# A change to a kernel

A Trainium2 kernel in raw Bass. Each change is traced through the code before it is run; then its result is given, and at the end why.

## The inputs

From the reference program:

~~~python
D_MODEL = 1024
BATCH = 1
SEQ = 256
DEPTH = 2
CHUNK = 64
N_MIXERS = 2
N_SSD_LAYERS = (DEPTH + 1) // 2
N_ATTN_LAYERS = DEPTH // 2
EPS = 1e-6
SSD_EXPAND = 2
SSD_D_INNER = SSD_EXPAND * D_MODEL
SSD_HEAD_DIM = 64
SSD_HEADS = SSD_D_INNER // SSD_HEAD_DIM
SSD_GROUPS = 4
SSD_HEADS_PER_GROUP = SSD_HEADS // SSD_GROUPS
SSD_STATE = 128
SSD_CONV = 4
SSD_CONV_CH = SSD_D_INNER + 2 * SSD_GROUPS * SSD_STATE
SSD_IN = SSD_D_INNER + SSD_CONV_CH + SSD_HEADS
ATTN_HEADS = 8
ATTN_HEAD_DIM = D_MODEL // ATTN_HEADS // 2
ATTN_V_DIM = 2 * ATTN_HEAD_DIM
ATTN_IN = 3 * D_MODEL
ROPE_THETA = 500000.0
ROPE_DIM = ATTN_HEAD_DIM // 4
Q_BLOCK = 128
D_FF = 2816
FFN_CONV = 3
N_A = DEPTH // 2
N_B = DEPTH - N_A
MEM_LEN = 256
MEM_HEADS = 4
MEM_HEAD_DIM = D_MODEL // 8
MEM_WIDTH = MEM_HEADS * MEM_HEAD_DIM
CONV_DIM = D_MODEL
CONV_WIDTH = 3
FOX_HEADS = 8
FOX_HEAD_DIM = D_MODEL // FOX_HEADS
FOX_WIDTH = FOX_HEADS * FOX_HEAD_DIM
D_FF_2 = ((8 * D_MODEL // 3 + 255) // 256) * 256
def setup_inputs(seed=0):
    out = dict(first_inputs(seed))
    for name, value in second_inputs(seed + 1).items():
        if name != "x":
            out[name + "_2"] = value
    return out
def setup_inputs(seed=0):
    import zlib
    import numpy as np
    out = dict(_drawn_inputs(seed))
    spreads = {}
    factors = {'ssd_conv_b': 2.775,
     'attn_q_norm_g': 2.885,
     'attn_k_norm_g': 2.957,
     'attn_lk1': 3.189,
     'attn_lk2': 5.004,
     'attn_subln_g': 3.048,
     'ffn_conv_b': 3.653,
     'ffn_norm_2': 4.304,
     'mix_norm_2': 2.909,
     'mem_norm_2': 8.0,
     'kv_norm_2': 8.0,
     'final_norm_2': 2.731}
    for name, (base, spread) in spreads.items():
        noise = np.random.default_rng([zlib.crc32(name.encode()), seed]).standard_normal(out[name].shape)
        drawn = base * np.exp(spread * noise) if base else spread * noise
        out[name] = __import__('jax').numpy.asarray(drawn.astype(out[name].dtype))
    for name, factor in factors.items():
        out[name] = (out[name] * factor).astype(out[name].dtype)
    return out
~~~

## The kernel

This version passes the check below. Parts that the changes do not touch are left out, as marked.

~~~python
import math
from contextlib import ExitStack, contextmanager
import numpy as np
import concourse.bass as bass
from concourse import mybir
F32 = mybir.dt.float32
F32R = mybir.dt.float32r
I32 = mybir.dt.int32
ACT = mybir.ActivationFunctionType
ALU = mybir.AluOpType
AX_X = mybir.AxisListType.X
P = 128
T = 256
TH = T // P
D = 1024
DK = D // P
# ... lines 17 to 37 left out
SSD_INNER, SSD_GROUPS, SSD_STATE, SSD_HEADS, SSD_HD, SSD_TAPS = 2048, 4, 128, 32, 64, 4
# ... lines 39 to 43 left out
SSD_XBC = SSD_INNER + 2 * SSD_GROUPS * SSD_STATE
FF = 2816
FT = FF // P
FU = FT // 2
ATT_HEADS, ATT_HD = 8, 64
# ... lines 49 to 59 left out
        self.sem, self.n, self.step, self.loop, self.per = sem, start, step, None, 0
    def value(self, ahead=0):
        v = (self.n + ahead) * self.step
        return v if self.loop is None else v + self.loop * (self.per * self.step)
    def plus(self):
        self.n += 1
        return self.step
    def next(self, n=1):
        self.n += n
        return self.value()
# ... lines 70 to 74 left out
        self.eng, self.sem, self.all = eng, sem, {}
# ... lines 76 to 146 left out
def build_program(nc, A, out):
    with ExitStack() as ctx:
# ... lines 149 to 171 left out
        ident = sb("ident", [P, P])
        ones = sb("ones", [P, P])
# ... lines 174 to 186 left out
        S = sb("scratch", [P, 7168])
# ... lines 188 to 196 left out
        ps = ctx.enter_context(nc.psum_tensor("ps", [P, 8, 512], F32))
        STAT, FFN_STAT = 7, 3
        mem_squares, mem_partial = proj[:, 24:32, :], proj[:, 32, :]
        squares = scr(0, DK, T)
        partial = scr(2048, T)
# ... lines 202 to 227 left out
        sp = [scr(5632 + 64 * i, TH, 32) for i in range(8)]
# ... lines 229 to 245 left out
        out_tok = scr(2304, TH, D)
        gained = proj[:, 0:DK, :]
        row_store = nc.dram_tensor("ssd_decay_rows", (SSD_HEADS, T), F32, kind="Internal").ap()
        key_store = nc.dram_tensor("fox_key_rows", (FOX_HEADS, T), F32, kind="Internal").ap()
        OUT = out.rearrange("b (a p) n -> p (b a) n", p=P)
# ... lines 251 to 256 left out
        def bank(b, n=2):
# ... lines 258 to 267 left out
        def vcol(name, i):
            return vec[:, bass.ds(COL[name] + i, 1)]
# ... lines 270 to 301 left out
        def _(sp_eng):
            sp = sp_eng
            c = Counts(sp, sem)
            final_ready = c("final_ready")
            second_ready = c("second_ready")
            lo_split = c("lo_split", -RING)
            stored = c("stored", step=16)
# ... lines 309 to 379 left out
            for kind, name, idx, first, n in STREAM:
# ... lines 381 to 421 left out
                for j in range(peeled + trips * RING, n):
                    if swaps and j >= swaps[0]:
                        swap_rows(j - swaps[0] + swaps[1])
# ... lines 425 to 435 stand in the diff
            made = Counts(pool, sem)("pool_made")
            def fill(view, value):
                pool.wait_ge(made.sem, made.value())
# ... lines 439 to 443 left out
            fill(ident[:], 0.0)
            select(ident[:], [[-1, P]], 0, 1, 1.0)
            for m, v in ((ones, 1.0), (upper, 1.0), (half_ones, 0.0),
# ... lines 447 to 462 left out
            pool.wait_ge(sem("turned"), TURNED_BEFORE_DIFF)
# ... lines 464 to 466 left out
        def _(pe):
# ... lines 468 to 470 left out
            bank_summed = c("bank_summed")
# ... lines 472 to 506 left out
            shifted = c("shifted")
            setup_read = c("setup_read")
            small_done = c("small_done")
# ... lines 510 to 515 stand in the diff
            stat_done = c("stat_done")
            state_done = c("state_done")
            x_dec_ready = c("x_dec_ready")
            x_taken = c("x_taken")
# ... lines 520 to 523 left out
            sums_ready = c("sums_ready")
            turned = c("turned")
# ... lines 526 to 531 left out
            def up_unit(first=False, ks=range(DK), b=None, reused=True, split=True, by_token=False, freed=None):
# ... lines 533 to 541 left out
                for k in ks:
                    if first:
                        pe.wait_ge(h_ready.sem, h_ready.next())
                    for a in range(2):
                        o = ps[:, 4 + s if b is None else b, a * T:(a + 1) * T]
                        if by_token:
                            tok = slice(a * P, (a + 1) * P)
                            mm(o, h_hi[:, k, tok], wh[:, k, :], start=(k == 0 and a == 0), stop=False,
                               skip_group_check=True)
                            mm(o, h_hi[:, k, tok], wl[:, k, :], start=False, stop=False, skip_group_check=True)
                            last = mm(o, h_lo[:, k, tok], wh[:, k, :], start=False, stop=(k == DK - 1),
                                      skip_group_check=True)
                            continue
                        hi, lo = wh[:, k, a * P:(a + 1) * P], wl[:, k, a * P:(a + 1) * P]
                        mm(o, hi, h_hi[:, k, :], start=(k == 0 and a == 0), stop=False, skip_group_check=True)
                        mm(o, hi, h_lo[:, k, :], start=False, stop=False, skip_group_check=True)
                        last = mm(o, lo, h_hi[:, k, :], start=False, stop=(k == DK - 1), skip_group_check=True)
# ... lines 559 to 563 left out
            def wide_unit(b, first=False, ks=range(DK), reused=False):
# ... lines 565 to 572 left out
                for k in ks:
                    if first:
                        pe.wait_ge(h_ready.sem, h_ready.next())
                    for a in range(2):
                        mm(ps[:, b + a, :], wh[:, k, a * P:(a + 1) * P], h[:, k, :, :].rearrange("p c t -> p (c t)"),
                           start=(k == 0), stop=False, skip_group_check=True)
                        last = mm(ps[:, b + a, 0:T], wl[:, k, a * P:(a + 1) * P], h_hi[:, k, :],
                                  start=False, stop=(k == DK - 1), skip_group_check=True)
                if ks[-1] == DK - 1:
                    last.then_inc(su_done.sem, su_done.plus())
                    slot[0] = (s + 1) % RING
            def woven(n, bank_of=lambda j: None):
                def step(t):
                    if t < 2 * n:
                        up_unit(ks=range(t % 2 * DK // 2, (t % 2 + 1) * DK // 2), b=bank_of(t // 2))
                return step
            def down_unit(first=False, last=False, ms=range(DK), begin=True, end=True):
                s = slot[0]
                if begin:
                    pe.wait_ge(lo_split.sem, lo_split.next())
                    pe.wait_ge(hid_ready.sem, hid_ready.next())
                wh = w_hi[:, s, :].rearrange("p (k n) -> p k n", k=2)
                wl = w_lo[:, s, :].rearrange("p (k n) -> p k n", k=2)
                for m in ms:
                    o = ps[:, m // 2, (m % 2) * T:(m % 2 + 1) * T]
                    for k in range(2):
                        hi, lo = wh[:, k, m * P:(m + 1) * P], wl[:, k, m * P:(m + 1) * P]
                        mm(o, hi, act_hi[:, s, k, :], start=(first and k == 0 and m % 2 == 0), stop=False,
                           skip_group_check=True)
                        mm(o, hi, act_lo[:, s, k, :], start=False, stop=False, skip_group_check=True)
                        ins = mm(o, lo, act_hi[:, s, k, :], start=False, stop=(k == 1), skip_group_check=True)
                    if last and m % 2:
                        ins.then_inc(bank_summed.sem, bank_summed.plus())
                if end:
                    if not last:
                        ins.then_inc(su_done.sem, su_done.plus())
                    slot[0] = (s + 1) % RING
            def norm_sum(squares_sum=partial, b=STAT, columns=False):
                pe.wait_ge(sums_ready.sem, sums_ready.next())
                if columns:
                    for a in range(TH):
                        mm(ps[:, b, T + a:T + a + 1], squares_sum[:, a * P:(a + 1) * P], ones[:, 0:1],
                           start=True, stop=True)
                mm(ps[:, b, 0:T], ones[:], squares_sum, start=True,
                   stop=True).then_inc(stat_done.sem, stat_done.plus())
# ... lines 618 to 625 left out
            def second_up(squares_sum=partial, b=None, columns=False):
# ... lines 627 to 633 left out
            def downs(n):
                down_unit(first=True)
                trips = (n - 2) // RING if n >= 2 + 2 * RING else 0
                if trips:
                    with c.repeat(trips, {lo_split: RING, hid_ready: RING, su_done: RING}):
                        for _ in range(RING):
                            down_unit()
                for _ in range(n - 2 - RING * trips):
                    down_unit()
                down_unit(last=True)
            def ffn(stats=True, third=lambda: None, before_last_bank=None):
                wide_unit(4, first=True)
                if stats:
                    wide_unit(6, ks=range(DK // 2))
                    norm_sum(b=FFN_STAT)
                    wide_unit(6, ks=range(DK // 2, DK))
                else:
                    turn_small(FOX_HEADS, FFN_STAT)
                    wide_unit(6)
                wide_unit(0)
                third()
                wide_unit(6, reused=True)
                pe.wait_ge(evacuated.sem, evacuated.value(-1))
                if before_last_bank:
                    down_unit(first=True, ms=range(DK - 2), end=False)
                    before_last_bank()
                    down_unit(first=True, ms=range(DK - 2, DK), begin=False)
                else:
                    down_unit(first=True)
                with c.repeat(FU - 4, {lo_split: 3, evacuated: 2, su_done: 3, hid_ready: 1}):
                    wide_unit(4, reused=True)
                    wide_unit(6, reused=True)
                    down_unit()
                for _ in range(2):
                    wide_unit(4, reused=True)
                    wide_unit(6, reused=True)
                down_unit()
                down_unit()
                down_unit(last=True)
            def conv_ffn():
                def pair(b):
                    for a in range(2):
                        pe.wait_ge(evacuated.sem, evacuated.value(-3))
                        up_unit(b=b + a, reused=False)
                up_unit(first=True, b=4, reused=False)
# ... lines 679 to 684 left out
                down_unit(first=True)
                with c.repeat((FU - 3) // 2 - 1, {lo_split: 6, evacuated: 4, su_done: 6, hid_ready: 2}):
                    for b in (4, 6):
                        pair(b)
                        down_unit()
                pair(4)
                down_unit()
                pair(6)
                pair(4)
                for j in range(3):
                    down_unit(last=(j == 2))
            def turn_tiles(b, blocks):
                for j, t in enumerate(blocks):
                    last = nc.tensor.transpose(ps[:, b, j * P:(j + 1) * P], t, ident[:])
                last.then_inc(turned.sem, turned.plus())
            def turn_input(tok, banks=range(4)):
                for b in banks:
                    turn_tiles(b, [tok[:, a, (2 * b + j) * P:(2 * b + j + 1) * P]
                                   for j in range(2) for a in range(TH)])
            def small_product(n):
                pe.wait_ge(small_ready.sem, small_ready.next())
                o = ps[0:n, STAT, 0:T]
# ... lines 707 to 711 left out
            def turn_small(n, b=STAT, total=small_sum):
                pe.wait_ge(small_normed.sem, small_normed.next())
                for a in range(TH):
                    last = nc.tensor.transpose(ps[:, b, T + 32 * a:T + 32 * a + n],
                                               total[0:n, a * P:(a + 1) * P], ident[0:n, 0:n])
# ... lines 717 to 745 left out
            def ssd_pairs():
                def heads_out(p):
# ... lines 748 to 755 left out
                    for q in range(2):
                        h, m = (2 * p + q) % 8, seg[p % 4][:, q, :]
                        o = ps[64 * q:64 * q + 64, y_bank(p), :]
                        mm(o[:, P:T], x_tok[g % 2][1][:, h, :], m[:, P:T], start=False, stop=True,
                           skip_group_check=True)
                        last = mm(o[:, 0:P], x_tok[g % 2][0][:, h, :], m[:, 0:P], start=False, stop=True,
                                  skip_group_check=True)
# ... lines 763 to 881 left out
            nc.tensor.transpose(ps[:, 4, 0:FIRST_GAINS], vrows[0:FIRST_GAINS, 0:P],
                                ident[0:FIRST_GAINS, 0:FIRST_GAINS]).then_inc(turned.sem, turned.plus())
# ... lines 884 to 951 left out
            def o_sum(i):
                pe.wait_ge(o_squares.sem, o_squares.next())
                mm(ps[:, 6, :], ones[:], flat(o_sq[i]), start=True, stop=True).then_inc(o_summed.sem, o_summed.plus())
# ... lines 955 to 989 left out
            def gate_sums():
# ... lines 991 to 993 left out
                mm(ps[0:8, b, P:T], log_f[:, 0, :], ones[:], start=True, stop=False)
                mm(ps[0:8, b, P:T], log_f[:, 1, :], upper[:], start=False, stop=True)
                mm(ps[:, b, T:T + 8], upper[:], log_f[:, 0, :], start=True, stop=True)
                mm(ps[:, b, T + 8:T + 16], ones[:], log_f[:, 0, :], start=True, stop=False)
# ... lines 998 to 1001 left out
            ffn(stats=False, third=gate_sums, before_last_bank=gate_sums_read)
# ... lines 1003 to 1010 left out
            def out_quarter(i, q):
# ... lines 1012 to 1015 left out
                down_unit(first=(i == 0), ms=range(6 - 2 * q, 8 - 2 * q), begin=(q == 0), end=(q == 3))
# ... lines 1017 to 1020 left out
                    quarter = t - len(JOINT_UPS)
                    out_quarter(quarter // 4, quarter % 4)
            softmax_attention(("mem1", "fox"), joint_step)
            for q in range(1, 4):
                out_quarter(3, q)
# ... lines 1026 to 1039 stand in the diff
            c = Counts(act, sem)
            act_hi_made = c("act_hi_made")
            low_copied = c("low_copied")
            conv_base = c("conv_base")
# ... lines 1044 to 1053 left out
            second_ready = c("second_ready")
# ... lines 1055 to 1103 left out
            squares_made = c("squares_made")
            stat_done = c("stat_done")
# ... lines 1106 to 1110 left out
            turned = c("turned")
            x_ready = c("x_ready")
# ... lines 1113 to 1115 left out
            def split_part(part):
# ... lines 1117 to 1119 left out
                ins = f(w_hi[:, s, half], raw[:, s, half], ACT.Copy)
                if part:
                    ins.then_inc(hi_split.sem, hi_split.plus())
                    unit[0] += 1
                    slot[0] = (s + 1) % RING
            def split(s):
                act.wait_ge(landed[s].sem, landed[s].next())
                f(w_hi[:, s, :], raw[:, s, :], ACT.Copy).then_inc(hi_split.sem, hi_split.plus())
# ... lines 1128 to 1170 left out
            def inverse_root(dst, src, scale):
                f(dst, src, ACT.Ln, bias=eps_col, scale=scale).then_inc(step.sem, step.plus())
# ... lines 1173 to 1177 left out
            def copy_low(w, b):
                f(f_in[:, w, :, :], low_part(b), ACT.Copy).then_inc(low_copied.sem, low_copied.plus())
            def norm(gain, g0, again=False, h=True, stats=True, renew=True, src=x, sq=squares, ahead=False,
                     wide=True, columns=None):
                for b in range(4):
                    if not again:
                        act.wait_ge(x_ready.sem, x_ready.next())
                    for k in (2 * b, 2 * b + 1):
                        if h:
                            f(h_hi[:, k, :], src[:, k, :], ACT.Copy,
                              scale=vcol(gain, g0 + k)).then_inc(h_hi_made.sem, h_hi_made.plus())
                if stats:
                    f(sq, src[:], ACT.Square).then_inc(squares_made.sem, squares_made.plus())
# ... lines 1191 to 1199 left out
                if stats:
                    logs_and_exps()
                    act.wait_ge(stat_done.sem, stat_done.next())
                    inverse_root(rstd[:], ps[:, FFN_STAT if ahead else STAT, 0:T], 1.0 / D).then_inc(rstd_ready.sem, rstd_ready.plus())
                    if columns:
                        root_columns(columns)
            def feed(src, j, s):
                f(act_hi[:, s, :, :], src[:, 2 * j:2 * j + 2, :],
                  ACT.Copy).then_inc(act_hi_made.sem, act_hi_made.plus())
# ... lines 1209 to 1223 left out
            def ffn(conv=None, ahead=True):
                def tap_and_bias(w, tile):
                    columns()
                    for a in range(2):
                        last = f(f_out[:, w, a, :], f_in[:, w, a, :], ACT.Identity,
                                 scale=vcol("ffn_conv_w", conv * 6 * FT + 4 * FT + a + tile),
# ... lines 1230 to 1255 left out
                def give(s):
                    act.wait_ge(hidden_ready.sem, hidden_ready.next())
                    f(act_hi[:, s, :, :], hidden, ACT.Copy).then_inc(act_hi_made.sem, act_hi_made.plus())
# ... lines 1259 to 1285 left out
            def softmax_attention(kinds, between=lambda n: None):
# ... lines 1287 to 1303 left out
                def copy_turned(n):
# ... lines 1305 to 1307 left out
                    f(probs_t[n % 2][:, 0:nk], ps[:, turned_bank(kind), 0:nk],
                      ACT.Copy).then_inc(probs_copied.sem, probs_copied.plus())
                def copy_out(n):
                    kind, h, _ = steps[n]
                    act.wait_ge(out_done.sem, out_done.next())
                    f(proj[:, attention(kind)[2] + h, :], ps[:, 7, 0:T], ACT.Copy).then_inc(out_read.sem, out_read.plus())
# ... lines 1314 to 1326 left out
            def softplus(sp=sp):
# ... lines 1328 to 1331 left out
                f(sp[2], sp[1], ACT.Exp, scale=-1.0).then_inc(sp_exp.sem, sp_exp.plus())
# ... lines 1333 to 1348 left out
            def conv_xbc(j, s):
# ... lines 1350 to 1354 left out
                for a in range(2):
                    last = f(o[:, a, :], conv_in[:, a, :], ACT.Identity,
                             scale=vcol("ssd_conv_w", j * 2 + (3 * SSD_XBC // P + a)),
# ... lines 1358 to 1366 left out
            def take_input(b):
                if b >= 2:
                    act.wait_ge(turned.sem, b + 2)
                    f(x[:, 2 * b:2 * b + 2, :], bank(b), ACT.Copy).then_inc(x_ready.sem, 1)
                act.wait_ge(x_ready.sem, x_ready.next())
                for k in (2 * b, 2 * b + 1):
                    f(h_hi[:, k, :], x[:, k, :], ACT.Copy,
                      scale=vcol("norm_mix_g", k)).then_inc(h_hi_made.sem, h_hi_made.plus())
# ... lines 1375 to 1386 left out
            f(squares, x[:], ACT.Square).then_inc(squares_made.sem, squares_made.plus())
            split(2)
            small_weights()
            act.wait_ge(stat_done.sem, stat_done.next())
            inverse_root(rstd[:], ps[:, STAT, 0:T], 1.0 / D).then_inc(rstd_ready.sem, rstd_ready.plus())
# ... lines 1392 to 1408 left out
            def take_x(g, a, b):
                act.wait_ge(turned.sem, TURNED_BEFORE_X + 2 * g + a + 1)
                f(flat(x_tok[g % 2][a]), ps[:, b, :], ACT.Copy).then_inc(x_taken.sem, x_taken.plus())
            def state_copy(g, b):
                act.wait_ge(state_done.sem, state_done.next())
                f(state[g % 2], ps[:, b, :], ACT.Copy).then_inc(state_ready.sem, state_ready.plus())
# ... lines 1415 to 1444 left out
            def group_square(g):
                act.wait_ge(gated.sem, gated.next(4))
                f(group_squares[g], proj[:, 16 + 4 * g:20 + 4 * g, :],
                  ACT.Square).then_inc(y_squares.sem, y_squares.plus())
            def group_root(g):
                rs = group_rs[g % 3]
                act.wait_ge(group_sum.sem, group_sum.next())
                f(rs, ps[:, 5, 0:T], ACT.Ln, bias=eps_col,
                  scale=1.0 / (SSD_INNER // SSD_GROUPS)).then_inc(step.sem, step.plus())
                act.wait_ge(step.sem, step.value())
                f(rs, rs, ACT.Exp, scale=-0.5).then_inc(group_rstd.sem, group_rstd.plus())
# ... lines 1456 to 1504 left out
            def qk_square(j):
                f(qk_sq[j % 3], proj[:, 2 * j:2 * j + 2, :], ACT.Square).then_inc(qk_squares.sem, qk_squares.plus())
            def qk_root(j):
                act.wait_ge(qk_summed.sem, qk_summed.next())
                f(flat(qk_rn[j % 3]), ps[:, j % 2, :], ACT.Ln, bias=eps_col,
                  scale=1.0 / ATT_HD).then_inc(qk_logs.sem, qk_logs.plus())
                act.wait_ge(qk_logs.sem, qk_logs.value())
                f(qk_rn[j % 3], qk_rn[j % 3], ACT.Exp, scale=-0.5).then_inc(qk_rstd.sem, qk_rstd.plus())
            def part_queries(j):
                act.wait_ge(qk_rotated.sem, qk_rotated.next())
                q = proj[:, 2 * j:2 * j + 2, :]
                f(second_q[j], q, ACT.Copy, scale=halves[:, 1:2]).then_inc(step.sem, step.plus())
                act.wait_ge(step.sem, step.value())
                f(q, q, ACT.Copy, scale=halves[:, 0:1]).then_inc(q_parted.sem, q_parted.plus())
            for n in range(11):
                one_unit(late=skip)
                if n == 2:
                    act.wait_ge(trig_in.sem, trig_in.next())
                    f(sin[:], scr(5632, T), ACT.Sin).then_inc(step.sem, step.plus())
                    f(cos[:], scr(5632, T), ACT.Sin, scale=0.5).then_inc(half_sin.sem, half_sin.plus())
# ... lines 1525 to 1533 left out
                if n == 1:
                    f(mem_squares, mem_raw[:], ACT.Square).then_inc(squares_made.sem, squares_made.plus())
            half_h_read = c("half_h_read")
            act.wait_ge(half_h_read.sem, half_h_read.next())
            for k in range(DK):
                if k == DK // 2:
                    act.wait_ge(su_done.sem, su_done.next())
                f(h_hi[:, k, :], mem_raw[:, k, :], ACT.Copy,
                  scale=vcol("mem_norm_2", k)).then_inc(h_hi_made.sem, h_hi_made.plus())
            split_next()
            skip(11, 0)
            act.wait_ge(stat_done.sem, stat_done.next())
            inverse_root(rstd[:], ps[:, STAT, 0:T], 1.0 / D).then_inc(rstd_ready.sem, rstd_ready.plus())
            root_columns(VALUE_COLUMNS[1])
            heads_out, out_slot = proj[:, 24:32, :], (slot[0] + 8) % RING
            def o_square(i):
                act.wait_ge(out_read.sem, out_read.value())
                f(o_sq[i], proj[:, 24 + 2 * i:26 + 2 * i, :], ACT.Square).then_inc(o_squares.sem, o_squares.plus())
# ... lines 1552 to 1602 left out
            ffn()
# ... lines 1604 to 1608 left out
            f(small_hi[:, :, 0:FOX_HEADS], small_raw[:, :, 0:FOX_HEADS],
              ACT.Copy).then_inc(small_hi_made.sem, small_hi_made.plus())
            units(8, late=skip, evacuated=1)
            act.wait_ge(small_done.sem, small_done.next(2))
            norm("ffn_norm_2", 2 * DK, again=True, stats=False, renew=None)
            softplus()
            ffn(ahead=False)
# ... lines 1616 to 1636 left out
            softmax_attention(("mem1", "fox"), joint_step)
            for _ in range(2):
                act.wait_ge(su_done.sem, su_done.next())
                split_next()
# ... lines 1641 to 1656 stand in the diff
            tt, stt, ts = v.tensor_tensor, v.scalar_tensor_tensor, v.tensor_scalar
            c = Counts(dve, sem)
            bank_summed = c("bank_summed")
            cb_read = c("cb_read")
# ... lines 1661 to 1673 left out
            decay_rate = c("decay_rate")
            decay_ready = c("decay_ready")
            evacuated = c("evacuated")
# ... lines 1677 to 1683 stand in the diff
            gated = c("gated")
            gated_input = c("gated_input")
            group_rstd = c("group_rstd")
# ... lines 1687 to 1735 left out
            squares_made = c("squares_made")
            step = c("vec_step")
            su_done = c("su_done")
            sums_ready = c("sums_ready")
            trig_in = c("trig_in")
            turned = c("turned")
            x_ready = c("x_ready")
# ... lines 1743 to 1748 left out
            def split_part(part):
# ... lines 1750 to 1752 left out
                ins = tt(w_lo[:, s, half], raw[:, s, half], f32(w_hi[:, s, half]), ALU.subtract)
                if part:
                    ins.then_inc(lo_split.sem, lo_split.plus())
# ... lines 1756 to 1793 left out
            def merge(w, b):
                dve.wait_ge(low_copied.sem, low_copied.next())
                tt(f_in[:, w, :, :], main_part(b), f_in[:, w, :, :], ALU.add).then_inc(step.sem, step.plus())
            def evacuate_narrow(w, b):
                tt(f_in[:, w, :, :], bank(b), rows(rstd[:], 2), ALU.mult).then_inc(evacuated.sem, evacuated.plus())
            def scale(w):
# ... lines 1800 to 1813 left out
            def residual(scale=1.0):
                def take(b):
                    dve.wait_ge(bank_summed.sem, bank_summed.next())
                    t = x[:, 2 * b:2 * b + 2, :]
                    stt(t, bank(b), scale, t, ALU.mult, ALU.add).then_inc(x_ready.sem, x_ready.plus())
                return take
            def add_chunks(sq, total):
                for half in (4, 2):
                    tt(sq[:, 0:half, :], sq[:, 0:half, :], sq[:, half:2 * half, :],
                       ALU.add).then_inc(step.sem, step.plus())
                    dve.wait_ge(step.sem, step.value())
                tt(total, sq[:, 0, :], sq[:, 1, :], ALU.add).then_inc(sums_ready.sem, sums_ready.plus())
            def norm(gain, g0, take=None, stats=True, renew=True, src=x, sq=squares, total=partial,
# ... lines 1827 to 1837 left out
                if stats:
                    dve.wait_ge(squares_made.sem, squares_made.next())
# ... lines 1840 to 1872 left out
            def ffn(conv=None, ahead=True, third=lambda: None):
                first = (slot[0] - ahead) % RING
                def taps(w, tile):
                    dve.wait_ge(conv_base.sem, conv_base.next())
                    for d in (1, 2):
                        for a in range(2):
# ... lines 1879 to 1881 left out
                            ins = stt(o, f_in[:, w, a, 0:T - d],
                                      vcol("ffn_conv_w", conv * 6 * FT + (2 - d) * 2 * FT + a + tile), o,
                                      ALU.mult, ALU.add)
                            if d == 1:
                                ins.then_inc(step.sem, step.plus())
# ... lines 1887 to 1949 left out
            def copy_values(dst, b0):
                for i, d in enumerate(dst):
                    dve.wait_ge(turned.sem, turned.next())
# ... lines 1953 to 1957 left out
            def softplus(negate, bias, n, b=STAT, sp=sp):
                dve.wait_ge(small_turned.sem, small_turned.next())
                o = ps[:, b, T:T + 64].rearrange("p (a n) -> p a n", a=TH)[:, :, 0:n]
                tt(sp[0][:, :, 0:n], o, rows(bias, TH), ALU.add).then_inc(step.sem, step.plus())
# ... lines 1962 to 1965 left out
                ts(sp[3], sp[2], 1.0, None, ALU.add).then_inc(sp_one.sem, sp_one.plus())
                dve.wait_ge(sp_one.sem, sp_one.value())
                ts(sp[5], sp[3], -1.0, None, ALU.add).then_inc(step.sem, step.plus())
                dve.wait_ge(step.sem, step.value())
                ts(sp[6], sp[5], 0.0, None, ALU.is_equal).then_inc(step.sem, step.plus())
                dve.wait_ge(step.sem, step.value())
                tt(sp[5], sp[5], sp[6], ALU.add).then_inc(step.sem, step.plus())
# ... lines 1973 to 2079 left out
            def conv_xbc(j, s, renew):
# ... lines 2081 to 2087 left out
                for d in (1, 2, 3):
                    for a in range(2):
# ... lines 2090 to 2092 left out
                        ins = stt(o, conv_in[:, a, 0:T - d],
# ... lines 2094 to 2121 left out
            def take_b():
# ... lines 2123 to 2125 left out
                for a in range(TH):
                    ins = tt(cb[:, :, a, :], bank(1 + a, 4), rows(upper[:], 4), ALU.mult)
# ... lines 2128 to 2138 left out
            def segments(p):
# ... lines 2140 to 2142 left out
                for q in range(2):
                    ins = tt(seg[p % 4][:, q, :].rearrange("p (a t) -> p a t", a=TH),
# ... lines 2145 to 2189 left out
            def take_y(p):
# ... lines 2191 to 2194 left out
                stt(t, t, heads[:, 3, p:p + 1], ps[:, y_bank(p), 0:T], ALU.mult,
                    ALU.add).then_inc(y_read.sem, y_read.plus())
# ... lines 2197 to 2202 left out
            def norm_tiles(i):
                if i % 2 == 0:
                    dve.wait_ge(group_rstd.sem, group_rstd.next())
                for t in (2 * i, 2 * i + 1):
                    ins = stt(proj[:, 16 + t, :], proj[:, 16 + t, :], vcol("ssd_norm_g", t), group_rs[i // 2 % 3],
                              ALU.mult, ALU.mult)
                ins.then_inc(source_ready.sem, source_ready.plus())
# ... lines 2210 to 2256 left out
            for b in range(4):
                dve.wait_ge(turned.sem, turned.next())
# ... lines 2259 to 2264 left out
            ts(ang, ang, freq_col, None, ALU.mult).then_inc(step.sem, step.plus())
            dve.wait_ge(step.sem, step.value())
            ts(turns, ang, 1.0 / (2 * math.pi), ROUND, ALU.mult, ALU.add).then_inc(step.sem, step.plus())
            dve.wait_ge(step.sem, step.value())
            ts(turns, turns, -ROUND, None, ALU.add).then_inc(step.sem, step.plus())
            dve.wait_ge(step.sem, step.value())
            stt(ang, turns, -TWO_PI_HI, ang, ALU.mult, ALU.add).then_inc(step.sem, step.plus())
            dve.wait_ge(step.sem, step.value())
            stt(ang, turns, -TWO_PI_LO, ang, ALU.mult, ALU.add).then_inc(step.sem, step.plus())
            dve.wait_ge(step.sem, step.value())
            ts(ang, ang, 3.1415925, -3.1415925, ALU.min, ALU.max).then_inc(trig_in.sem, trig_in.plus())
            lam = scr(6656, 4, 64)
            for i in range(2):
                tt(lam[:, 2 * i, :], lam[:, 2 * i, :], lam[:, 2 * i + 1, :], ALU.mult).then_inc(step.sem, step.plus())
                dve.wait_ge(step.sem, step.value())
                v.tensor_reduce(cols[:, 6 + i:7 + i], lam[:, 2 * i, :], AX_X,
                                ALU.add).then_inc(lam_in.sem, lam_in.plus())
            one_unit(to_proj(0), 2)
            dve.wait_ge(squares_made.sem, squares_made.next())
            add_chunks(mem_squares, mem_partial)
            def finish_tables():
# ... lines 2286 to 2288 left out
                ts(cos[:], cos[:], -2.0, 1.0, ALU.mult, ALU.add).then_inc(step.sem, step.plus())
# ... lines 2290 to 2292 left out
                ts(lam_col, lam_col, -LAMBDA_INIT, None, ALU.add).then_inc(step.sem, step.plus())
                ts(subln_col, vcol("attn_subln_g", 0), 1.0 - LAMBDA_INIT, None, ALU.mult).then_inc(step.sem, step.plus())
# ... lines 2295 to 2299 left out
            def rotate_pair(j, parts=range(3)):
# ... lines 2301 to 2309 left out
                if 2 in parts:
                    dve.wait_ge(step.sem, step.value())
                    tt(t, qk_a, qk_b, ALU.add).then_inc(qk_rotated.sem, qk_rotated.plus())
# ... lines 2313 to 2342 left out
            def norm_heads(i):
                dve.wait_ge(o_rstd.sem, o_rstd.next())
                o = proj[:, 24 + 2 * i:26 + 2 * i, :]
                stt(o, o, subln_col, o_rs[i], ALU.mult, ALU.mult).then_inc(source_ready.sem, source_ready.plus())
# ... lines 2347 to 2380 left out
            for d in (1, 2):
                for k in range(DK):
                    o = proj[:, 28 + k, d:T]
                    stt(o, proj[:, 8 + k, 0:T - d], vcol("a_conv_w_2", (2 - d) * DK + k), o,
                        ALU.mult, ALU.add).then_inc(step.sem, step.plus())
# ... lines 2386 to 2411 left out
            ts(log_f, sp[7][:, :, 0:FOX_HEADS], -1.0, None, ALU.mult).then_inc(log_f_ready.sem, log_f_ready.plus())
            def read_gate_sums():
                dve.wait_ge(cum_f_done.sem, cum_f_done.next())
                v.tensor_copy(cum_f, ps[:, FFN_STAT, T:T + 16].rearrange("p (a h) -> p a h", a=TH))
                ts(neg_cum[0:FOX_HEADS, :], ps[0:FOX_HEADS, FFN_STAT, 0:T], -1.0, None,
                   ALU.mult).then_inc(cum_f_read.sem, cum_f_read.plus())
            ffn(ahead=False, third=read_gate_sums)
# ... lines 2419 to 2423 left out
            def mask_keys(i):
                rows_of = key_rows[i // 2]
                if i % 2:
                    tt(rows_of[:, :, P:T], rows_of[:, :, P:T], rows(causal_mask[:, P:T], 4),
                       ALU.add).then_inc(step.sem, step.plus())
                else:
                    tt(first_rows[:, 2 * i:2 * i + 4, :], rows_of[:, :, 0:P], rows(causal_mask[:, P:T], 4),
                       ALU.add).then_inc(step.sem, step.plus())
# ... lines 2432 to 2449 left out
            dve.wait_ge(su_done.sem, su_done.next())
            split_next()
            dve.wait_ge(su_done.sem, su_done.next())
# ... lines 2453 to 2470 stand in the diff
    import concourse.bacc as _bacc
    from concourse import mybir as _mybir
    from concourse.bass_utils import run_bass_kernel_spmd as _run
    nc = _bacc.Bacc("TRN2", target_bir_lowering=False, num_devices=1)
    arrays, args = {}, {}
    for name, value in inputs.items():
# ... lines 2477 to 2484 left out
~~~

## The check

Each version is built for the chip and then run in the instruction-level simulator with its race detector on. The run must end, and the outputs must be finite and agree with the reference within bounds. A version can fail by a data race, a semaphore race, a deadlock, NaN or inf, wrong values, a read of memory that it has not written, or a refusal by the build. The simulator fills memory that was never written with NaN and refuses most reads of bytes that still belong to an earlier tile. The race detector takes semaphore waits and drains, with what follows from them, as order. Queue order serves between TensorE's matmuls and transposes, except in the row-tile case below; on another engine it does not order a compute instruction's write after an earlier compute instruction's read, whatever the distance. It also counts as data races, when nothing orders them, two engines on one PSUM bank and 32-partition quadrant, reads included; two matmuls from different row tiles of one tiling mode into one bank and quadrant; and two Pool instructions in which different Q7 cores both read or both write the same 16 partitions, the cores being counted from each operand's start partition. A wait on an engine's compute instruction covers its earlier compute instructions. Most reads of SBUF or PSUM bytes last written under another tensor's name are refused, padding included.

## Change 1, to the kernel above

~~~diff
--- before.py
+++ after.py
@@ -425,11 +425,13 @@
                     load_unit(first + j, (u + j) % RING)
                 u += n
             assert u == UNITS
-            sp.wait_ge(final_ready.sem, final_ready.next(2))
-            sp.dma_start(OUT[:, 0, :], out_tok[:, 0, :]).then_inc(stored.sem, stored.plus())
-            sp.wait_ge(second_ready.sem, second_ready.next(2))
-            sp.dma_start(OUT[:, 1, :], out_tok[:, 1, :]).then_inc(stored.sem, stored.plus())
-            sp.wait_ge(stored.sem, stored.value())
+            sp.wait_ge(final_ready.sem, final_ready.next())
+            sp.dma_start(OUT[:, 0, 0:512], out_tok[:, 0, 0:512]).then_inc(stored.sem, stored.plus())
+            sp.wait_ge(second_ready.sem, second_ready.next())
+            sp.dma_start(OUT[:, 1, 0:512], out_tok[:, 1, 0:512]).then_inc(stored.sem, stored.plus())
+            sp.wait_ge(final_ready.sem, final_ready.next())
+            sp.dma_start(OUT[:, 0, 512:1024], out_tok[:, 0, 512:1024]).then_inc(stored.sem, stored.plus())
+            sp.wait_ge(stored.sem, stored.next())
         @block.gpsimd
         def _(pool):
             g = nc.gpsimd
@@ -510,6 +512,10 @@
             small_normed = c("small_normed")
             small_turned = c("small_turned")
             final_x = c("final_x")
+            last_x = c("last_x")
+            final_squares = c("final_squares")
+            final_sum = c("final_sum")
+            final_turned = c("final_turned")
             exps_done = c("exps_done")
             small_ready = c("small_ready")
             staged = c("staged", step=16)
@@ -1026,14 +1032,31 @@
             down_unit()
             down_unit(last=True)
             ffn()
-            for b in range(2):
-                pe.wait_ge(final_x.sem, final_x.next())
+            def turn_final(b, a):
+                for j in range(4):
+                    last = nc.tensor.transpose(ps[:, 2 * b + a, j * P:(j + 1) * P],
+                                               gained[:, 4 * b + j, a * P:(a + 1) * P], ident[:])
+                last.then_inc(final_turned.sem, final_turned.plus())
+            def sum_tile(k, start=False, stop=False):
                 for a in range(TH):
-                    turn_tiles(2 * b + a, [gained[:, 4 * b + j, a * P:(a + 1) * P] for j in range(4)])
-            pe.wait_ge(sums_ready.sem, sums_ready.next())
-            for a in range(TH):
-                last = mm(ps[:, STAT, a:a + 1], partial[:, a * P:(a + 1) * P], ones[:, 0:1], start=True, stop=True)
+                    last = mm(ps[:, STAT, a:a + 1], squares[:, k, a * P:(a + 1) * P], ones[:, 0:1],
+                              start=(start and a == 0), stop=stop, skip_group_check=True)
+                return last
+            pe.wait_ge(final_sum.sem, final_sum.next())
+            sum_tile(0, start=True)
+            sum_tile(1)
+            final_squares.n = 4
+            for k in range(4, DK):
+                pe.wait_ge(final_squares.sem, final_squares.next())
+                last = sum_tile(k, stop=(k == DK - 1))
             last.then_inc(stat_done.sem, stat_done.plus())
+            pe.wait_ge(final_x.sem, final_x.next())
+            turn_final(0, 0)
+            turn_final(0, 1)
+            pe.wait_ge(final_x.sem, final_x.next())
+            pe.wait_ge(last_x.sem, last_x.next())
+            turn_final(1, 0)
+            turn_final(1, 1)
         @block.scalar
         def _(act):
             f = nc.scalar.activation
@@ -1641,16 +1664,38 @@
             norm("ffn_norm_2", 3 * DK, ahead=True)
             ffn()
             logs_and_exps()
-            for b in range(4):
+            final_x = c("final_x")
+            final_squares = c("final_squares")
+            final_turned = c("final_turned")
+            stored = c("stored", step=16)
+            def final_square(k):
+                f(squares[:, k, :], x[:, k, :], ACT.Square).then_inc(final_squares.sem, final_squares.plus())
+            def final_gain(k):
+                return f(gained[:, k, :], x[:, k, :], ACT.Copy, scale=vcol("final_norm_2", k))
+            for b in range(2):
                 act.wait_ge(x_ready.sem, x_ready.next())
                 for k in (2 * b, 2 * b + 1):
-                    f(squares[:, k, :], x[:, k, :], ACT.Square).then_inc(squares_made.sem, squares_made.plus())
+                    final_square(k)
+                for k in (2 * b, 2 * b + 1):
+                    last = final_gain(k)
+            last.then_inc(final_x.sem, final_x.plus())
+            act.wait_ge(x_ready.sem, x_ready.next())
+            final_square(4)
+            final_square(5)
+            final_gain(4)
+            final_gain(5).then_inc(final_x.sem, final_x.plus())
+            act.wait_ge(x_ready.sem, x_ready.next())
+            final_square(6)
+            final_square(7)
             act.wait_ge(stat_done.sem, stat_done.next())
             inverse_root(cols[:, 8:10], ps[:, STAT, 0:TH], 1.0 / D).then_inc(rstd_ready.sem, rstd_ready.plus())
             act.wait_ge(rstd_ready.sem, rstd_ready.value())
             for b in range(2):
+                act.wait_ge(final_turned.sem, final_turned.next(2))
                 f(out_tok[:, 1, 512 * b:512 * b + 512], ps[:, 2 * b + 1, :], ACT.Copy,
                   scale=cols[:, 9:10]).then_inc(second_ready.sem, second_ready.plus())
+            act.wait_ge(second_ready.sem, 2)
+            act.dma_start(OUT[:, 1, 512:1024], out_tok[:, 1, 512:1024]).then_inc(stored.sem, stored.plus())
         @block.vector
         def _(dve):
             v = nc.vector
@@ -1677,7 +1722,10 @@
             exps_done = c("exps_done")
             extras = c("extras_staged", step=16)
             final_ready = c("final_ready")
-            final_x = c("final_x")
+            last_x = c("last_x")
+            final_squares = c("final_squares")
+            final_sum = c("final_sum")
+            final_turned = c("final_turned")
             freq_done = c("freq_done")
             gate_act = c("gate_act")
             gate_ready = c("gate_ready")
@@ -2453,18 +2501,21 @@
             norm("ffn_norm_2", 3 * DK, residual(), ahead=True)
             ffn()
             take = residual(0.5)
-            for b in range(4):
-                take(b)
+            def final_gain(k):
                 dve.wait_ge(x_ready.sem, x_ready.value())
-                for k in (2 * b, 2 * b + 1):
-                    ins = ts(gained[:, k, :], x[:, k, :], vcol("final_norm_2", k), None, ALU.mult)
-                if b % 2:
-                    ins.then_inc(final_x.sem, final_x.plus())
-            dve.wait_ge(squares_made.sem, squares_made.next(DK))
-            add_chunks(squares, partial)
-            dve.wait_ge(turned.sem, turned.next(4))
+                return ts(gained[:, k, :], x[:, k, :], vcol("final_norm_2", k), None, ALU.mult)
+            take(0)
+            take(1)
+            dve.wait_ge(final_squares.sem, final_squares.next(4))
+            tt(squares[:, 0:2, :], squares[:, 0:2, :], squares[:, 2:4, :],
+               ALU.add).then_inc(final_sum.sem, final_sum.plus())
+            take(2)
+            take(3)
+            final_gain(6)
+            final_gain(7).then_inc(last_x.sem, last_x.plus())
             dve.wait_ge(rstd_ready.sem, rstd_ready.next())
             for b in range(2):
+                dve.wait_ge(final_turned.sem, 2 * b + 1)
                 ts(out_tok[:, 0, 512 * b:512 * b + 512], ps[:, 2 * b, :], cols[:, 8:9], None,
                    ALU.mult).then_inc(final_ready.sem, final_ready.plus())
 def kernel(**inputs):
~~~

### Trace

1. The hunks in order.
   - SP: four half-row stores, three issued here. Waits are `final_ready` 1, `second_ready` 1, `final_ready` 2, then `stored.next()`.
   - PE names: `last_x`, `final_squares`, `final_sum`, `final_turned`.
   - PE tail: `turn_final` writes banks 0 to 3 from `gained`. `sum_tile` writes bank 7 (`STAT`), columns 0 and 1, from `squares`.
   - ACT tail: squares of all eight tiles, gains for tiles 0 to 5, a wait on `final_turned`, and one DMA of `OUT[:, 1, 512:1024]`.
   - DVE names: `final_x` goes, four names come.
   - DVE tail: `take(0..3)`, one add over `squares`, gains for tiles 6 and 7, and waits on `final_turned`.

2. Does SP's last wait have the right total? Its three `stored.plus()` calls bring n to 3, and `stored.next()` makes it 4, so the wait is for 64. ACT's DMA adds 16 to the same semaphore, and 4 x 16 = 64. DMAs from two queues share the semaphore, and the Trainium skill's DMA page warns that an intermediate count does not say which transfer landed. Here the only wait is for the full sum, which needs every one of the four, so the warning does not bite.

3. Are the stored bytes ready? DVE's b=0 writes `out_tok[:, 0, 0:512]` and raises `final_ready` to 1; b=1 writes 512:1024 and raises it to 2. ACT's b=0 writes `out_tok[:, 1, 0:512]` and raises `second_ready` to 1, and SP stores that half. For the last quarter ACT runs `act.wait_ge(second_ready.sem, 2)` before its own DMA, so issue order is not relied on. The old SP code waited `next(2)` once on each semaphore, so both start at 0. The four slices cover both values of a and both halves, once each. An ACT-issued DMA is legal (HWDGE), with no cast or transpose.

4. Can the engines block each other?
   - DVE runs `take(0)`, `take(1)` (x_ready +2) and waits `final_squares` 4.
   - ACT waits x_ready +1, squares 0 and 1, gains 0 and 1; waits +2, squares 2 and 3 (count 4), gains 2 and 3, `final_x` 1. It needs nothing from later DVE code.
   - DVE adds (`final_sum` 1), then `take(2)`, `take(3)`, gains 6 and 7, `last_x` 1, and waits `rstd_ready`.
   - ACT takes +3: squares 4 and 5, gains 4 and 5, `final_x` 2. It takes +4: squares 6 and 7 (count 8), then waits `stat_done`.
   - PE waits `final_sum` 1, then sets `final_squares.n = 4` and waits 5, 6, 7, 8. It raises `stat_done`, and its later waits `final_x` 1, 2 and `last_x` 1 are all raised before ACT or DVE blocks.
   - ACT writes the root (`rstd_ready`) and DVE goes on. `final_turned` reaches 1, 2, 3, 4 in order, meeting DVE's 1 and 3 and ACT's `next(2)` values 2 and 4.

   No cycle exists.

5. Is the sum complete and counted once? DVE makes tile 0 = 0+2 and tile 1 = 1+3. PE sums tiles 0, 1, 4, 5, 6, 7. All eight original squares enter once. The add writes exactly onto its first input and only reads tiles 2 and 3; ACT meanwhile writes only tiles 4 to 7. PE reads tiles 0 and 1 after `final_sum`, so that is ordered.

6. Do the start flags break column 1? At k=0, a=0 has start true: bank 7's bits are cleared over all four quadrants and column 0 is overwritten. At a=1, start is false and the bit at column 1 is clear, so it is overwritten. From k=1 on both columns have their bits set and add. No later start falls in bank 7, since `turn_final` targets banks 0 to 3 only. That matches the PSUM page's first idiom: one `first_mm`, disjoint columns. Each output is 128 partitions by one column, contracting 128 rows, the shape of the old product. ACT reads `ps[:, STAT, 0:TH]` after `stat_done` on the last matmul, so the column-1 suspicion closes.

7. Is bank 7 free when the sum starts? The last FFN's wide units use 6 and 7. The last down units wait `hid_ready`, which follows the hidden values made from those banks. `take(0)` waits `bank_summed` from the last down unit, and `final_sum` comes after it. The bodies of the FFN evacuations are partly left out, but this dependency chain is in print through `down_unit`.

8. Are banks 0 to 3 overwritten too early? `take(b)` reads bank b. Banks 0 and 1 are transposed into after `final_x` 1, which ACT raises after x_ready from takes 0 and 1. Banks 2 and 3 come after `last_x`, which DVE raises after waiting for x_ready of take 3. While PE fills banks 0 and 1, DVE may read 2 or 3 and ACT bank 7: different banks. Afterwards DVE reads bank 0 after count 1 while PE writes bank 1. ACT reads bank 1 after count 2 while PE writes 2 and 3. DVE reads bank 2 after count 3, ACT reads bank 3 after count 4. No bank has two engines at once.

9. Is every transposed tile written? `turn_final(0, a)` reads `gained` 0 to 3: `last = final_gain(3)` carries `final_x`, which covers gains 0 to 2. `turn_final(1, a)` reads 4 to 7: 4 and 5 under `final_x` 2, 6 and 7 under `last_x`. Block j of bank 2b+a holds features 512b+128j for token half a, matching `out_tok[:, a, 512 * b:...]`.

10. ACT now writes `gained`, that is `proj[:, 0:DK, :]`, where DVE did before. Could older reads of those bytes be open? ACT's first gain follows an x_ready wait. That increment comes after a DVE wait on the last `bank_summed`, so it covers DVE's and PE's earlier work. ACT's own earlier reads come before its last `act_hi_made` increments, whose consumers precede the last down unit. The final FFN's buffer placement is left out, but any operand of it lies behind the same chain.

11. ACT's scale operand `vcol("final_norm_2", k)`: ACT already reads `vec` this way for `mem_norm_2` and `ffn_norm_2`. The code filling that column is left out, but it is set-up work, far before the tail. ACT Copy with a [P,1] scale is used in `norm`.

12. Scratch overlap: `squares` is 0 to 2048, `out_tok` 2304 to 4352, so they are disjoint. ACT writes `out_tok` after `stat_done`, which follows `final_sum` on DVE and thus the FFN. DVE writes it after `rstd_ready`. ACT's root uses `step` between Ln and Exp, and ACT waits `rstd_ready` before reading `cols[:, 9:10]`.

13. Removed signals: the eight `squares_made` increments went with `next(DK)`, four `turned` increments with `next(4)`, and one `sums_ready` with PE's wait. Four semaphores are added; the total cannot be formed from the printed lines, and growth is small.

14. The riskiest new access is `sum_tile`'s column 1 with no start of its own, closed by `start=(start and a == 0)` at k=0 with no later start in bank 7. Next is the transpose over banks 2 and 3, closed by `pe.wait_ge(last_x.sem, last_x.next())`. No fault was found in the counts, the orders or the values. The forecast is a pass, with the remaining doubt in left-out allocation code.

Verdict before the run: it passes the check (chance of passing: 90 in 100).

### Result

The version passed the check. It also gave the right result on a Trainium2 chip.

## Why change 1 passed

A near version failed with a data race:

~~~text
PsumBankConflict: PSUM bank conflict (core 0): DVE READ(ps) and the earlier PE WRITE(ps) both use PSUM bank 3, partitions 0-31, and nothing orders them: the earlier instruction is PE instruction #13014 and engine DVE is only synchronized with PE instructions through #13008.
Prior Instruction I-10812 :  PE Matmult out=[dt.float32@ps_set+1792:[[4096, 128], [1, 256]]] in=[dt.float32r@down_in_hi_set+768:[[1536, 128], [1, 256]], dt.float32r@weights_lo_set+3968:[[6144, 128], [1, 128]]] start_tensor_calc=False stop_tensor_calc=True tile_size=(128, 128) tile_position=(0, 0)  update:S[bank_summed]++1
[cut]
~~~

From that version to this one (the hunks that bear on the fault; 4 others are left out):

~~~diff
--- before.py
+++ after.py
@@ -608,5 +608,5 @@
                         mm(o, hi, act_lo[:, s, k, :], start=False, stop=False, skip_group_check=True)
                         ins = mm(o, lo, act_hi[:, s, k, :], start=False, stop=(k == 1), skip_group_check=True)
-                    if last and m in summed:
+                    if last and m % 2:
                         ins.then_inc(bank_summed.sem, bank_summed.plus())
                 if end:
@@ -676,5 +676,5 @@
                 down_unit()
                 down_unit()
-                down_unit(last=True, summed=summed)
+                down_unit(last=True)
             def conv_ffn():
                 def pair(b):
@@ -1032,5 +1032,5 @@
             down_unit()
             down_unit(last=True)
-            ffn(summed=(1, 3, 5, 6, 7))
+            ffn()
             def turn_final(b, a):
                 for j in range(4):
@@ -2501,9 +2502,4 @@
             ffn()
             take = residual(0.5)
-            def take_tile(k):
-                dve.wait_ge(bank_summed.sem, bank_summed.next())
-                t = x[:, k, :]
-                stt(t, ps[:, k // 2, k % 2 * T:(k % 2 + 1) * T], 0.5, t,
-                    ALU.mult, ALU.add).then_inc(x_ready.sem, x_ready.plus())
             def final_gain(k):
                 dve.wait_ge(x_ready.sem, x_ready.value())
@@ -2512,13 +2508,9 @@
             take(1)
             dve.wait_ge(final_squares.sem, final_squares.next(4))
-            tt(squares[:, 0:2, :], squares[:, 0:2, :], squares[:, 2:4, :], ALU.add).then_inc(step.sem, step.plus())
+            tt(squares[:, 0:2, :], squares[:, 0:2, :], squares[:, 2:4, :],
+               ALU.add).then_inc(final_sum.sem, final_sum.plus())
             take(2)
-            take_tile(6)
+            take(3)
             final_gain(6)
-            take_tile(7)
-            dve.wait_ge(step.sem, step.value())
-            dve.wait_ge(final_squares.sem, final_squares.next(2))
-            tt(squares[:, 0:2, :], squares[:, 0:2, :], squares[:, 4:6, :],
-               ALU.add).then_inc(final_sum.sem, final_sum.plus())
             final_gain(7).then_inc(last_x.sem, last_x.plus())
             dve.wait_ge(rstd_ready.sem, rstd_ready.next())
~~~

The easiest place to break is the handoff of banks 0 to 3 from the last down unit to DVE. In `down_unit`, tiles m=6 and m=7 both land in bank 3 (`ps[:, m // 2, ...]`). `if last and m % 2:` increments `bank_summed` only on the odd tile's final matmul, so `take(3)` reads bank 3 after PE's last write there.

The near version called `ffn(summed=(1, 3, 5, 6, 7))` and ran `take_tile(6)` on the increment from m=6. PE went on to m=7 in the same bank while DVE read the first half. The message fits: the prior write I-10812 starts at `ps_set+1792`, which is 3·512+256, the m=7 half, and carries `bank_summed`, while DVE was synchronized with PE only through #13008. Each m tile takes six matmuls, and 13014 - 6 = 13008, so #13008 is the last matmul of m=6. The printed message does not name the DVE instruction, but the read that waits for that increment is `take_tile(6)`.

The message states the deciding rule. The Trainium skill's PSUM page agrees: a PE write and a DVE access to one bank and quadrant at once collide, even at disjoint columns.

After the takes, PE transposes into banks 0 and 1 only after `final_x` 1, and into banks 2 and 3 only after `last_x`. Each output copy waits on `final_turned`. In bank 7 a single start on column 0 clears the bits, so column 1 overwrites and then accumulates.

The trace in hindsight. The forecast was right. Steps 4, 6 and 8 carried it: no wait cycle, one start in bank 7, ordered reuse of banks 0 to 3.

Step 10 is false where it says the x_ready increment "comes after a DVE wait on the last `bank_summed`". The last down unit gives four increments, and `take(0)` waits for the first.

Step 8 is also false, though harmlessly, where it says that DVE may read bank 2 or 3 while PE fills banks 0 and 1. PE first waits for `final_squares` 8, which ACT raises only after the x_ready of `take(3)`, and DVE's next read of bank 2 waits for `final_turned` 3.

Step 8 concluded "No bank has two engines at once" without testing `take(b)` against `m % 2` in `down_unit`, the place the near version broke.

The pass settles, for the checker, the doubts resting on left-out lines: buffer placement in step 10, the `vec` fill in step 11, the semaphore total in step 13. The chip's result was right too.

To carry over. When a tail that consumes PSUM is split or reordered, check that each reader's wait covers the last PE write to the whole bank, not only to the columns read, because disjoint columns of one bank and quadrant still collide.
